# A change to a kernel

A Trainium2 kernel in raw Bass. Each change is traced through the code before it is run; then its result is given, and at the end why.

## The inputs

From the reference program:

~~~python
D_MODEL = 1024
BATCH = 1
SEQ = 512
DEPTH = 1
GRID_W = 64
CTX_LEN = 256
M_HEADS = 8
M_QK_DIM = 64
M_V_DIM = 128
M_QK = M_HEADS * M_QK_DIM
M_V = M_HEADS * M_V_DIM
M_CHUNK = 64
H_HEADS = 8
H_K_DIM = 128
H_V_DIM = 128
H_K = H_HEADS * H_K_DIM
H_V = H_HEADS * H_V_DIM
H_CHUNK = 16
FFN_HIDDEN = 2816
N_MOD = 9
EPS = 1e-6
PROJ_SIZES = (M_QK, M_QK, M_V, M_V, 2 * M_HEADS, 2 * M_HEADS,
              H_K, 2 * H_K, H_V, H_V, D_MODEL, D_MODEL)
ATTN_HEADS = 8
KV_HEADS = 2
HEAD_DIM = 64
Q_PER_KV = ATTN_HEADS // KV_HEADS
ATTN_WIDTH = ATTN_HEADS * HEAD_DIM
KV_WIDTH = KV_HEADS * HEAD_DIM
SSM_WIDTH = D_MODEL - ATTN_WIDTH
SSM_GROUP = 16
SSM_GROUPS = SSM_WIDTH // SSM_GROUP
SSM_STATE = 64
CMP_BLOCK = 32
CMP_STRIDE = 16
CMP_HIDDEN = 256
SEL_BLOCK = 64
SEL_TOPN = 16
WINDOW = 512
Q_BLOCK = 128
FORCE_SCORE = 1.0e4
ROPE_THETA = 10000.0
FFN_DIM = 2816
CONV_WIDTH = 3
NORM_EPS = 1e-6
IN_WIDTH = ATTN_WIDTH + 6 * KV_WIDTH + 3 * ATTN_HEADS + SSM_WIDTH
def setup_inputs(seed=0):
    out = dict(first_inputs(seed))
    for name, value in second_inputs(seed + 1).items():
        if name != "x":
            out[name + "_2"] = value
    return out
def setup_inputs(seed=0):
    import zlib
    import numpy as np
    out = dict(_drawn_inputs(seed))
    spreads = {}
    factors = {'lam_re_2': 200.0,
     'lam_im_2': 32.24,
     'log_step_2': 38.008,
     'b_re_2': 36.68,
     'b_im_2': 38.072,
     'c_re_2': 37.624,
     'c_im_2': 37.152}
    for name, (base, spread) in spreads.items():
        noise = np.random.default_rng([zlib.crc32(name.encode()), seed]).standard_normal(out[name].shape)
        drawn = base * np.exp(spread * noise) if base else spread * noise
        out[name] = jnp.asarray(drawn.astype(out[name].dtype))
    for name, factor in factors.items():
        out[name] = (out[name] * factor).astype(out[name].dtype)
    return out
~~~

## The kernel

This version passes the check below. Parts that the changes do not touch are left out, as marked.

~~~python
import math
from contextlib import ExitStack
import numpy as np
import concourse.bass as bass
from concourse import mybir
F32 = mybir.dt.float32
FR = mybir.dt.float32r
U8 = mybir.dt.uint8
ALU = mybir.AluOpType
ACT = mybir.ActivationFunctionType
AX = mybir.AxisListType
D = 1024
KT = 8
TL = 512
TC = 256
# ... lines 16 to 19 left out
GR1 = (4, 4, 4, 4, 4, 2)
# ... lines 21 to 58 left out
CH = 8
NC = TL // CH
def shape_constants():
# ... lines 62 to 74 left out
    half = 32
# ... lines 76 to 186 left out
    vec = {
        "cc": np.stack([f["c"][0].reshape(8, 128).T, f["c_ctx"].reshape(8, 128).T], 2).reshape(128, 16),
        "c2": cols(f["c_2"][0]),
        "ada_b": cols(f["ada_b"][0]), "ada2_b": cols(f["b_ada_2"][0]),
        "g_ffn1": cols(f["ffn1_norm"][0]), "g_mix": cols(f["mix_norm"][0]),
        "g_ffn2": cols(f["ffn2_norm"][0]), "g_fin": cols(f["final_norm"]),
# ... lines 193 to 215 left out
    def of(self, *event):
        self.n += self.by
        if self.value.setdefault(event, self.n) != self.n:
            raise ValueError(f"{event} happens twice")
        return self.sem, self.by
    def at(self, *event):
        return self, self.value.get(event, 0)
# ... lines 223 to 230 left out
    def wait_ge(self, signal, value):
        if self.counting:
            return
        if value <= 0:
            raise ValueError(f"no such event of {signal.value}")
        if self.met.get(id(signal), 0) < value:
            self.met[id(signal)] = value
            self.e.wait_ge(signal.sem, value)
class Ring:
    def __init__(self, bufs):
        self.bufs, self.of = list(bufs), {}
# ... lines 242 to 244 left out
    def take(self, w, *key):
        i, events = self.free.pop(0)
        for signal, *event in events:
            w.wait_ge(*signal.at(*event))
        self.of[key] = i
        return self.bufs[i]
    def give(self, key, *events):
        self.free.append((self.of[key], events))
    def __call__(self, *key):
        return self.bufs[self.of.get(key, 0)]
def mm(e, out, l, r, st, sp):
    return e.matmul(out, l, r, start=st, stop=sp)
# ... lines 257 to 271 left out
def build(nc, dr, out_dram, ctx):
    signals, rings = [], []
    def sig(name, by=1):
        signals.append(Signal(ctx.enter_context(nc.semaphore(name)), by))
# ... lines 276 to 296 left out
    def rows(ap, k):
        return ap.rearrange("p (k t) -> p k t", k=k)
# ... lines 299 to 303 left out
    X = al("x", KT * TL)
    xv = rows(X, KT)
# ... lines 306 to 314 left out
    YT = al("yt", 512)
    base = len(held)
    def vec(n):
        o, c = VOFF[n]
        return VECS[:, o:o + c]
# ... lines 320 to 327 left out
    modv = mod.rearrange("p (f c) -> p f c", c=2)
# ... lines 329 to 331 left out
    h1l, h1c, h2l = [sm(8) for _ in range(3)]
# ... lines 333 to 339 left out
    def m1(i, c=0):
        return modv[:, 8 * i:8 * i + 8, c]
    def m2(i):
        return mod2[:, 8 * i:8 * i + 8]
    XC = al("xc", KT * TC)
    xcv = rows(XC, KT)
# ... lines 346 to 356 left out
    HALF = (TL + TC) // 2
    FORMS = ("P1", "P2", "P3", "P5", "P7", "P6", "P4")
    NF = 4 * HALF
    FXH = al("fh", 7 * NF, FR)
    FXL = al("fl", 7 * NF, FR)
    back_to(len(held) - 1)
    FXF = al("ff", 7 * NF)
    def form(z, P):
        o = NF * FORMS.index(P)
        return z[:, o:o + NF]
# ... lines 367 to 370 left out
    f1_hid = pair("h", max(GR1), TL + TC)
    NOP = 7
    OPH = [al("oh", 512, FR) for _ in range(5)]
    OPL = [al("ol", 512, FR) for _ in range(5)]
# ... lines 375 to 381 left out
    T_W = YT[:, 0:HALF]
    masks = CSTS[:, COFF["rmF"][0]:NCST]
    T_U = [masks[:, HALF * i:HALF * i + HALF] for i in range(2)]
    T_V = masks[:, 2 * HALF:3 * HALF]
# ... lines 386 to 446 left out
    DN = [sm(2) for _ in range(2)]
# ... lines 448 to 472 left out
    A1 = al("a1", 1024)
# ... lines 474 to 547 left out
    banks = ring([p[:, :] for p in PS])
# ... lines 549 to 552 left out
    setup = sig("setup")
# ... lines 554 to 557 left out
    mvV = sig("mv_dve")
# ... lines 559 to 561 left out
    siluA, gateV, gateP = sig("ffn_silu"), sig("ffn_gate"), sig("ffn_gate_pool")
    hidA, hidP = sig("ffn_hid_hi"), sig("ffn_hid_lo")
# ... lines 564 to 566 left out
    def weight(key):
# ... lines 568 to 595 left out
    def act_square(e, w, name, src, T, k, sq, gain=1.0):
# ... lines 597 to 677 left out
    def amp(e, w, name, g, sc, dst):
        e.scalar_tensor_tensor(out=dst, in0=sc, scalar=1.0, in1=g, op0=ALU.add, op1=ALU.mult).then_inc(*setup.of(name))
    def half(e, w, name, v, dst):
        e.tensor_scalar(dst, v, 0.5, None, ALU.mult).then_inc(*setup.of(name))
# ... lines 682 to 728 left out
    def dve_start(e, w):
        w.wait_ge(*ld.at("vec"))
        e.memset(eps, EPS).then_inc(*setup.of("eps"))
        e.tensor_tensor(mx, lbl[:, :, 0, :], lbl[:, :, 1, :], ALU.max).then_inc(*setup.of("lb_max"))
        w.wait_ge(*setup.at("lb_max"))
        e.tensor_tensor(e0, lbl[:, :, 0, :], mx, ALU.subtract).then_inc(*setup.of("lb_sub0"))
        e.tensor_tensor(e1, lbl[:, :, 1, :], mx, ALU.subtract).then_inc(*setup.of("lb_sub1"))
        w.wait_ge(*smallA.at("e1"))
        w.wait_ge(*setup.at("lb_sub1"))
        e.tensor_tensor(mx, e0, e1, ALU.add).then_inc(*setup.of("lb_sum"))
        w.wait_ge(*setup.at("lb_sum"))
        e.reciprocal(mx, mx).then_inc(*setup.of("lb_inv"))
        w.wait_ge(*setup.at("lb_inv"))
        e.tensor_tensor(lb, e0, mx, ALU.mult).then_inc(*setup.of("lb"))
        w.wait_ge(*setup.at("lb"))
        e.tensor_scalar(olb, lb, -1.0, 1.0, ALU.mult, ALU.add).then_inc(*setup.of("olb"))
# ... lines 745 to 750 left out
        e.tensor_tensor(modv[:, 0:16, :], banks("rowT")[:, 0:32].rearrange("p (f c) -> p f c", c=2),
                        vec("ada_b")[:, 0:16].unsqueeze(2).to_broadcast([128, 16, 2]), ALU.add).then_inc(*setup.of("mod"))
        w.wait_ge(*setup.at("mod"))
        amp(e, w, "a1l", vec("g_ffn1"), m1(1), a1l)
        amp(e, w, "a1c", vec("g_ffn1"), m1(1, 1), a1c)
    MV = [("adat", u, 2 if u < 20 else 1) for u in range(8, 36)]
    MV_1 = len(MV)
    MV += [("adat2", u, 1) for u in range(24)]
    cbL, cbA = [sig(f"cb{i}", 16) for i in range(2)], sig("cb_act")
    def dve_mv(e, w, n):
        if n >= len(MV):
            return
        name, u, nv = MV[n]
        ap, there = weight((name, u, 2048))
        w.wait_ge(*cbA.at("c2" if n >= MV_1 else "c"))
        w.wait_ge(*there)
        for j in range(2):
            wv = ap[:, 1024 * j:1024 * j + 1024]
            f = 2 * u + j
            for c in range(nv):
                dst = modv[:, f, c:c + 1] if name == "adat" else mod2[:, f:f + 1]
                v = CB2 if name == "adat2" else CB[c]
                if c + 1 < nv and n + j:
# ... lines 774 to 786 stand in the diff
        e.tensor_tensor(modv[:, 24:40, 1], modv[:, 24:40, 1], vec("ada_b")[:, 24:40], ALU.add).then_inc(*setup.of("mod_c"))
        w.wait_ge(*setup.at("mod_c"))
        amp(e, w, "aml", vec("g_mix"), m1(4), aml)
        amp(e, w, "amc", vec("g_mix"), m1(4, 1), amc)
        amp(e, w, "a2l", vec("g_ffn2"), m1(7), a2l)
        half(e, w, "h2l", m1(8), h2l)
    def dve_mv_second(e, w):
        w.wait_ge(*mvV.at(len(MV) - 1, 1, 0))
        e.tensor_tensor(mod2, mod2, vec("ada2_b"), ALU.add).then_inc(*setup.of("mod2"))
        w.wait_ge(*setup.at("mod2"))
# ... lines 797 to 803 left out
    def split_hi(e, w, key, half_):
# ... lines 805 to 807 left out
        e.activation(hi[:, 0:key[2]], ap, ACT.Copy).then_inc(*hiA.of(key))
# ... lines 809 to 813 left out
    def split_hi1(e, w, key, high):
# ... lines 815 to 817 left out
        e.activation(hi[:, 0:key[2]], ap, ACT.Copy).then_inc(*hiA.of(key))
# ... lines 819 to 821 left out
    def split_lo1(e, w, key, high):
        ap, there = weight(key)
        w.wait_ge(*hiA.at(key))
        e.tensor_tensor(below(key), ap, high(key)[:, 0:key[2]].bitcast(F32), ALU.subtract).then_inc(*loV.of(key))
# ... lines 826 to 855 left out
        for i, ((name, src, T, gain, shift, rs, hi, lo), k) in enumerate(norm_seq(parts)):
# ... lines 857 to 865 left out
        for x, name, src, T, sq, gain, free in F.more["then"]:
            dve_square(e, w, name, T, m, sq)
    def pe_then(e, w, F):
        for x, name, src, T, sq, gain, free in F.more["then"]:
# ... lines 870 to 879 left out
            if F.more.get("tables") and F.tiles[i][0] == "in":
# ... lines 881 to 883 left out
    def act_ffn(e, w, F):
        hh_, hl_ = F.hid
        for i, (kind, n, q, j, key) in enumerate(F.tiles):
            if 2 <= i + 1 < len(F.tiles):
                split_hi(e, w, F.tiles[i + 1][4], F.more["half"])
            if F.more.get("tables") and i == 1:
                act_tables(e, w, 0)
                w.wait_ge(*cbL[1].at("c2"))
                e.activation(CB2, CB2, ACT.Silu).then_inc(*cbA.of("c2"))
# ... lines 893 to 902 left out
            for x, (xh, xl, T) in enumerate(F.xs):
                if F.more["gate"] == "swiglu":
                    w.wait_ge(*upP.at(F.name, j, 0, x))
                    s = F.more["sil"].take(w, F.name, j, x)
                    e.activation(s[:, 0:T], banks(F.name, j, 0, x)[:, 0:T], ACT.Silu).then_inc(*siluA.of(F.name, j, x))
# ... lines 908 to 942 left out
        for i, (kind, n, q, j, key) in enumerate(F.tiles):
            if 2 <= i + 1 < len(F.tiles):
                split_lo(e, w, F.tiles[i + 1][4], F.more["half"])
# ... lines 946 to 983 left out
                        e.scalar_tensor_tensor(out=dst[:, m, :], in0=banks(F.name, n, "dn", m, x)[:, o:o + T],
                                               scalar=g[:, m:m + 1], in1=dst[:, m, :], op0=ALU.mult,
                                               op1=ALU.add).then_inc(*accV.of(F.name, n, m, event))
                dve_second_rows(e, w, F, i)
    def pool_ffn(e, w, F):
        hh_, hl_ = F.hid
        for kind, n, q, j, key in F.tiles:
# ... lines 991 to 993 left out
            for x, (xh, xl, T) in enumerate(F.xs):
                if F.more["gate"] == "swiglu":
                    s = F.more["sil"](F.name, j, x)[:, 0:T]
                else:
                    zb, ub = F.more["bufs"]
                    s = ub(j, 0)
                    w.wait_ge(*siluA.at(F.name, j, x))
# ... lines 1001 to 1003 left out
                e.tensor_tensor(hl_[:, q, o:o + T], s, hh_[:, q, o:o + T].bitcast(F32),
                                ALU.subtract).then_inc(*hidP.of(F.name, j, x))
                o += T
    def pe_ffn(e, w, F):
# ... lines 1008 to 1013 left out
        def first_out(n, nk, wh, wl):
# ... lines 1015 to 1018 left out
            for ks in (range(nk - 1), (nk - 1,)):
                for y in range(2):
                    c = slice(128 * y, 128 * y + 128)
                    for x in range(len(F.xs)):
                        o, T = bounds[x]
                        b = banks(F.name, n, "dn", y, x)[:, 0:T]
                        for k in ks:
                            w.wait_ge(*hidP.at(F.name, sum(F.groups[:n]) + k, x))
# ... lines 1027 to 1030 left out
        kind, n, q, j, key = F.tiles[0]
        wh, wl = [rows(p, KT) for p in F.more["half"](key)]
        w.wait_ge(*loV.at(key))
        for x, (xh, xl, T) in enumerate(F.xs):
            for y in range(2):
                banks.take(w, F.name, j, y, x)
            for k in range(KT):
                for norm in F.more["norm"][x]:
                    w.wait_ge(*nlV.at(norm, k))
# ... lines 1040 to 1046 left out
        for i, (kind, n, q, j, key) in enumerate(F.tiles):
# ... lines 1048 to 1055 left out
            for y in range(2):
                c = slice(128 * y, 128 * y + 128)
                o = 0
                for x, (xh, xl, T) in enumerate(F.xs):
# ... lines 1060 to 1066 left out
                    elif kind == "out":
                        name = (F.name, n, "dn", 2 * q + y, x)
                        b = banks.take(w, *name)[:, 0:T]
                        for k in range(nk):
                            w.wait_ge(*hidP.at(F.name, sum(F.groups[:n]) + k, x))
                            m = pe_group3(e, b, wh, wl, c, hh_[:, :, o:o + T], hl_[:, :, o:o + T], k, k == 0, k == nk - 1)
                        m.then_inc(*dnP.of(F.name, n, 2 * q + y, x))
                        banks.give(name, (accV, F.name, n, 2 * q + y, F.more["emptied"][x]))
                    o += T
            if kind == "in" and F.more.get("tables"):
# ... lines 1077 to 1091 stand in the diff
    PARTS1 = [x for t in F1.tiles for x in parts1(t)]
# ... lines 1093 to 1102 stand in the diff
    def place(x):
        return PLACE1[x] % NOP
    def emptied1(w, x):
        i = PLACE1[x] - NOP
# ... lines 1107 to 1113 stand in the diff
        kind, j, P, *_ = x
        if kind == "in":
            if P not in PLAIN:
                return rows(OPF[place(x)], 4)
            k, c = PLAIN[P]
            return rows(weight(("f1i", j, 2048))[0], KT)[:, k:k + 4, c:c + 128]
        g = GR1[j]
        c = x[3]
        return weight(("f1o", 4 * j + P, 256 * g))[0][:, 512 * c:512 * c + 512]
    def here1(w, x):
        kind, j, P, *_ = x
        w.wait_ge(*weight(("f1i", j, 2048) if kind == "in" else ("f1o", 4 * j + P, 256 * GR1[j]))[1])
    def shaped(z, x):
        return rows(z[place(x)], 4) if x[0] == "in" else z[place(x)]
    def act_high1(e, w, x):
        if x[0] == "in" and x[2] not in PLAIN:
            w.wait_ge(*f1V.at("weight sum", x))
        else:
            here1(w, x)
            emptied1(w, x)
        e.activation(shaped(OPH, x), raw1(x), ACT.Copy).then_inc(*f1A.of("weight high", x))
    def dve_low1(e, w, x):
        w.wait_ge(*f1A.at("weight high", x))
        e.tensor_tensor(shaped(OPL, x), raw1(x), shaped(OPH, x).bitcast(F32), ALU.subtract).then_inc(*f1V.of("weight low", x))
    def dve_sum1(e, w, j, P):
        x = ("in", j, P)
        v = rows(weight(("f1i", j, 2048))[0], KT)
        a11, a12, a21, a22 = v[:, 0:4, 0:128], v[:, 4:8, 0:128], v[:, 0:4, 128:256], v[:, 4:8, 128:256]
        here1(w, x)
        emptied1(w, x)
        if P == "P5":
            a, b, op = a21, a22, ALU.add
        elif P == "P6":
            w.wait_ge(*f1V.at("weight sum", ("in", j, "P5")))
            a, b, op = raw1(("in", j, "P5")), a11, ALU.subtract
        elif P == "P3":
            w.wait_ge(*f1V.at("weight sum", ("in", j, "P6")))
            a, b, op = a12, raw1(("in", j, "P6")), ALU.subtract
        else:
            a, b, op = a11, a21, ALU.subtract
        e.tensor_tensor(raw1(x), a, b, op).then_inc(*f1V.of("weight sum", x))
    def sp_ffn1(e, w):
        def get(tile):
            load(e, w, tile[4], (f1V, "weight low", parts1(tile)[-1]))
        get(F1.tiles[0])
        get(F1.tiles[1])
        e.dma_start(CB[0], dr["crow"][:, 0:1024]).then_inc(*cbL[0].of("c"))
        e.dma_start(CB[1], dr["crow"][:, 1024:2048]).then_inc(*cbL[1].of("ctx"))
        for i in range(len(F1.tiles)):
            for c in range(FIRST1[i], FIRST1[i] + UNITS1[i]):
                name, u, nv = MV[c]
                load(e, w, (name, u, 2048), (mvV, c, 1, nv - 1))
# ... lines 1166 to 1172 stand in the diff
    def act_form(e, w, P, src):
        e.activation(form(FXH, P), form(FXF, src), ACT.Copy).then_inc(*f1A.of("form high", P))
    def act_norm1(e, w):
        def full(i):
            (name, src, T, gain, shift, rs), k = x_seq[i]
            y, b = ybuf1[i % 3], shift[:, k:k + 1]
            w.wait_ge(*f1V.at("scaled", name, k))
            if name == "x":
                e.activation(stage(k, 0), y[:, 0:HALF], ACT.Identity, bias=b).then_inc(*f1A.of("filled", "first", k))
# ... lines 1182 to 1218 stand in the diff
            if i >= 3:
                w.wait_ge(*f1A.at("filled", x_seq[i - 3][0][0], x_seq[i - 3][1]))
# ... lines 1221 to 1275 stand in the diff
        q = j - sum(GR1[:n])
        if n:
            w.wait_ge(*dnP.at("f1", n - 1, 7, 1))
        w.wait_ge(*gateV.at("f1", j, half))
        e.activation(hh_[:, q, HALF * half:HALF * half + HALF], T_V if half else T_W, ACT.Copy).then_inc(*hidA.of("f1", j, half))
    def act_ffn1(e, w):
        act_norm1(e, w)
        w.wait_ge(*cbL[0].at("c"))
        w.wait_ge(*cbL[1].at("ctx"))
        for v in CB:
            e.activation(v, v, ACT.Silu).then_inc(*cbA.of("c" if v is CB[1] else "first"))
        for i, (kind, n, q, j, key) in enumerate(F1.tiles):
            after = parts1(F1.tiles[i + 1]) if i + 1 < len(F1.tiles) else []
# ... lines 1289 to 1295 stand in the diff
                    w.wait_ge(*gateV.at("f1", j - 2, 0))
                e.activation(T_U[j % 2], banks("f1", j, "P1")[:, 0:HALF], ACT.Copy).then_inc(*f1A.of("copied", j, "P1"))
                high(*after[1:3])
                w.wait_ge(*f1V.at("combined", j, "C11"))
                e.activation(T_W, T_W, ACT.Silu).then_inc(*siluA.of("f1", j, 0))
                high(*after[3:5])
                w.wait_ge(*f1V.at("combined", j, "C12"))
                e.activation(T_V, T_V, ACT.Silu).then_inc(*siluA.of("f1", j, 1))
                high(*after[5:6])
                act_high_hid(e, w, j, 1)
                high(*after[6:7])
                act_high_hid(e, w, j, 0)
            else:
# ... lines 1309 to 1313 left out
                high(*after)
        for key in HGK[0:2]:
            split_hi1(e, w, key, hg_hi)
        act_then(e, w, F1, 3)
    def dve_ffn1(e, w):
        w.wait_ge(*setup.at("a1c"))
        dve_norm1(e, w)
        for i, (kind, n, q, j, key) in enumerate(F1.tiles):
            after = parts1(F1.tiles[i + 1]) if i + 1 < len(F1.tiles) else []
            sums = bool(after) and after[0][0] == "in"
            u = list(range(FIRST1[i], FIRST1[i] + UNITS1[i]))
# ... lines 1325 to 1332 stand in the diff
                for x in some:
                    dve_low1(e, w, x)
            def added(P):
                if sums:
                    dve_sum1(e, w, after[0][1], P)
# ... lines 1338 to 1343 stand in the diff
                added("P5")
                units(u[1:])
                w.wait_ge(*f1A.at("copied", j, "P1"))
                if j:
                    w.wait_ge(*hidP.at("f1", j - 1, 0))
                joined("P2", "C11", T_W, t_u)
                low(*after[1:2])
                added("P6")
                if sums:
                    low(*after[2:3])
                w.wait_ge(*f1V.at("combined", j, "C11"))
                joined("P6", "U2", t_u, t_u)
                if j:
                    w.wait_ge(*hidA.at("f1", j - 1, 1))
                    w.wait_ge(*hidP.at("f1", j - 1, 1))
                w.wait_ge(*f1V.at("combined", j, "U2"))
# ... lines 1360 to 1362 left out
                w.wait_ge(*f1V.at("combined", j, "V"))
                if j:
                    w.wait_ge(*gateV.at("f1", j - 1, 1))
# ... lines 1366 to 1370 left out
                w.wait_ge(*f1V.at("combined", j, "C22"))
# ... lines 1372 to 1374 left out
                w.wait_ge(*siluA.at("f1", j, 1))
                e.tensor_tensor(T_V, T_V, T_Y, ALU.mult).then_inc(*gateV.of("f1", j, 1))
                if sums:
                    low(*after[5:6])
                w.wait_ge(*f1V.at("combined", j, "U3"))
                joined("P4", "C21", t_u, t_u, ALU.subtract)
                w.wait_ge(*siluA.at("f1", j, 0))
                w.wait_ge(*f1V.at("combined", j, "C21"))
                e.tensor_tensor(T_W, T_W, t_u, ALU.mult).then_inc(*gateV.of("f1", j, 0))
# ... lines 1384 to 1393 left out
            else:
                low(*after)
                units(u[0:1])
            if n == LAST1 and q == 3:
                for key in HGK[0:2]:
                    split_lo1(e, w, key, hg_hi)
            for m in (2 * q, 2 * q + 1):
                if n == LAST1 and q and m < 7:
                    for k in (2 * q - 2, 2 * q - 1) if m % 2 == 0 else ():
                        dve_then(e, w, F1, k)
# ... lines 1404 to 1410 stand in the diff
                    e.scalar_tensor_tensor(out=dst[:, m, :], in0=banks("f1", n, "dn", m, x)[:, o:o + T],
                                           scalar=g[:, m:m + 1], in1=dst[:, m, :], op0=ALU.mult,
                                           op1=ALU.add).then_inc(*accV.of("f1", n, m, event))
            if sums:
                added("P3")
                low(*after[3:7])
            units(u[1:])
    def pool_ffn1(e, w):
        hh_, hl_ = f1_hid
        for kind, n, q, j, key in F1.tiles:
            if kind == "in":
                for half in (1, 0):
                    c = slice(HALF * half, HALF * half + HALF)
                    w.wait_ge(*hidA.at("f1", j, half))
                    e.tensor_tensor(hl_[:, q, c], T_V if half else T_W, hh_[:, q, c].bitcast(F32),
                                    ALU.subtract).then_inc(*hidP.of("f1", j, half))
    def pe_ffn1(e, w):
        hh_, hl_ = f1_hid
        def product(j, P):
            x = ("in", j, P)
            b = banks.take(w, "f1", j, P)
# ... lines 1432 to 1444 stand in the diff
                    if P == "P1":
                        banks.give(("f1", j, P), (f1A, "copied", j, P))
                    else:
                        banks.give(("f1", j, P), (f1V, "combined", j, read[P]))
                continue
            xs = parts1(F1.tiles[i])
            w.wait_ge(*f1V.at("weight low", xs[-1]))
# ... lines 1452 to 1460 stand in the diff
            def done(y, x, m):
                m.then_inc(*dnP.of("f1", n, 2 * q + y, x))
                banks.give(("f1", n, "dn", 2 * q + y, x), (accV, "f1", n, 2 * q + y, F1.more["emptied"][x]))
            four = [(y, x) for y in range(2) for x in range(2)]
            if q == 0:
                for y, x in four:
                    banks.take(w, "f1", n, "dn", y, x)
                for y, x in four:
                    for k in range(j - 1):
                        step(y, x, k)
# ... lines 1471 to 1494 left out
    def act_mix(e, w):
# ... lines 1496 to 1499 left out
        for k in range(KT):
            src, dst = columns(xms, x1h, k)
            w.wait_ge(*nmV.at("mx", k))
            e.activation(dst, src, ACT.Identity, bias=m1(3)[:, k:k + 1]).then_inc(*pmA.of(k))
# ... lines 1504 to 1510 left out
    def dve_mix(e, w):
        w.wait_ge(*end1[0].at(*end1[1:]))
        w.wait_ge(*setup.at("h2l"))
        w.wait_ge(*statA.at("mx", "exp"))
        for k in range(KT + 1):
# ... lines 1516 to 1518 left out
            if k:
                src, hi = columns(xms, x1h, k - 1)
# ... lines 1521 to 1578 left out
    FILL = [("whf", 0, "l", "b0", 0), ("whf", 0, "l", "b0", 1), ("whf", 0, "c", "b0", 2), ("whf", 1, "l", "b1", 0),
# ... lines 1580 to 1673 left out
    def act_hgrn(e, w):
        for item, *a in HG:
            if item == "fill":
                h, p = a
                name, half_, which, dst, part = FILL[p]
# ... lines 1679 to 1872 left out
    def pe_hgrn(e, w):
        def square(o, l, r, c, st=True, sp=True):
            return mm(e, o[:, 128 * c:128 * c + 128], l, r, st, sp)
        def first():
# ... lines 1877 to 1889 left out
        for item, *a in HG:
            if item == "fill":
                h, p = a
                name, half_, which, dst, part = FILL[p]
# ... lines 1894 to 2175 left out
    NTB = [XC[:, 516:774], XC[:, 774:1032]]
# ... lines 2177 to 2239 left out
    def dve_scan(e, w):
        split_lo1(e, w, MGK[0], mg_hi)
        for item, n in ML[2:]:
# ... lines 2243 to 2253 left out
            elif item == "div":
                for hf in range(2):
                    nt, dn = NTB[hf], DN[hf]
# ... lines 2257 to 2548 left out
    def act_tables(e, w, j):
# ... lines 2550 to 2557 left out
        jt, step = tab_step(j)
# ... lines 2559 to 2580 left out
    def dve_tables(e, w, j):
# ... lines 2582 to 2584 left out
        if j == 0:
# ... lines 2586 to 2592 left out
            tt(t1, s5c["ph"].unsqueeze(2).to_broadcast(wide), powers, ALU.mult).then_inc(*tbV.of("phm"))
            tt(t0, s5c["ls"].unsqueeze(2).to_broadcast(wide), powers, ALU.mult).then_inc(*tbV.of("lsm"))
# ... lines 2595 to 2601 left out
        jt, step = tab_step(j)
# ... lines 2603 to 2608 left out
        if step == 0:
            if jt == 0:
# ... lines 2611 to 2613 left out
                tt(p, p, T5[:, 0:288].unsqueeze(1).to_broadcast([128, 4, 288]), ALU.mult).then_inc(*tbV.of("pow"))
# ... lines 2615 to 2632 left out
            full = [128, 8, CH, 16]
# ... lines 2634 to 2643 left out
            tt(A1, A1, T5[:, 0:1024], ALU.add).then_inc(*tbV.of(jt, "A"))
# ... lines 2645 to 2668 left out
    def pe_tables(e, w, j):
        WP, WQ, CA, c, s, mg = s5_table(T5)
        jt, step = tab_step(j)
# ... lines 2672 to 2680 left out
        if step == 2:
            for v in range(2):
                b = banks.take(w, "tk", jt, v)
                w.wait_ge(*tbV.at(jt, "CA"))
                for g in range(4):
                    m = mm(e, b[0:16, 128 * g:128 * g + 128], BM[:, 4 * v + g, :],
                           CA[:, 4 * v + g, 0:CH, :].rearrange("p m c -> p (m c)"), True, True)
                m.then_inc(*tbP.of(jt, "K", v))
                banks.give(("tk", jt, v), (tbA, jt, "K", v))
    nfV, finV = sig("last_norm"), sig("last_norm_sum")
# ... lines 2691 to 2698 stand in the diff
    end2 = (accV, "f2", len(GR2) - 1, 7, 0)
    endN = (nfV, "fin", 7)
    def act_ffn2(e, w):
        w.wait_ge(*statP.at("n2"))
        act_rsqrt(e, w, "n2", banks("n2"), TL, D, f2_tmp[4])
        act_norm3(e, w, f2_parts, f2_tmp[0:3])
        w.wait_ge(*nlV.at("n2", KT - 1))
        act_ffn(e, w, F2)
        w.wait_ge(*statP.at("fin"))
        act_rsqrt(e, w, "fin", banks("fin"), TL, D, f2_tmp[4])
    def dve_ffn2(e, w):
        w.wait_ge(*endG[0].at(*endG[1:]))
        dve_norm3(e, w, f2_parts, f2_tmp[0:3])
        w.wait_ge(*nlV.at("n2", KT - 1))
# ... lines 2713 to 2716 left out
        e.tensor_tensor(f2_tmp[5], banks("b2"), f2_tmp[4], ALU.mult).then_inc(*finV.of("sum"))
        w.wait_ge(*finV.at("sum"))
# ... lines 2719 to 2730 left out
    def sp_b2(e, w):
# ... lines 2732 to 2740 left out
        w.wait_ge(*rpV.at(5, "sum"))
# ... lines 2742 to 2757 left out
    def act_proj(e, w):
        def first_parts(r):
            w.wait_ge(*rpV.at(r, "add"))
            for h in range(2):
                E, hi, lo = stacked(r, h)
                e.activation(hi, roped(r)[1][E, :], ACT.Copy).then_inc(*hqA.of(r, h))
        for r, name in enumerate(ROPE):
# ... lines 2765 to 2767 left out
            if r >= 2:
                w.wait_ge(*rpV.at(r - 2, "sum"))
# ... lines 2770 to 2777 left out
        for i in range(2):
            w.wait_ge(*prP.at("s", i))
            e.activation(rows(us[:, i, :], CH), banks("pr", "s", i).rearrange("p (k t) -> p t k", t=CH), ACT.Copy).then_inc(*usA.of(i))
        b2_half.give((B2K[4],), (prP, "s", 1))
        w.wait_ge(*rpV.at(6, "sum"))
# ... lines 2783 to 2788 left out
        for i in range(2, 4):
            w.wait_ge(*prP.at("s", i))
            e.activation(rows(us[:, i, :], CH), banks("pr", "s", i).rearrange("p (k t) -> p t k", t=CH), ACT.Copy).then_inc(*usA.of(i))
# ... lines 2792 to 2820 left out
                e.tensor_tensor(x1, x1, x2_, ALU.add).then_inc(*rpV.of(r, "add"))
# ... lines 2822 to 2824 left out
                    e.tensor_tensor(lo, x1[E, :], hi.bitcast(F32), ALU.subtract).then_inc(*rpV.of(r, "sum" if h else 0))
# ... lines 2826 to 2957 left out
    AU = [(n // 8, n % 8, 128 * (n // 8 + 1)) for n in range(32)]
# ... lines 2959 to 3150 left out
                    e.tensor_reduce(r, scv, AX.X, ALU.add).then_inc(*cmV.of(n, "sum"))
# ... lines 3152 to 3437 left out
    F3 = Ffn("f3", "f3i", "f3o", GR2, [(*f3_x, TL)], f3_hid, gate="conv", half=f3_half, conv=(cw, vec("conv_b")),
             bufs=(ring(ZB), ring(UB)), into=[(0, 0, TL, xv, m2(5), 0)], emptied=(0,),
             norm=(("n3",),), then=[(0, "out", xv, TL, Q3, None, None)])
# ... lines 3441 to 3551 left out
~~~

## The check

Each version is built for the chip and then run in the instruction-level simulator with its race detector on. The run must end, and the outputs must be finite and agree with the reference within bounds. A version can fail by a data race, a semaphore race, a deadlock, NaN or inf, wrong values, a read of memory that it has not written, or a refusal by the build. The simulator fills memory that was never written with NaN and refuses most reads of bytes that still belong to an earlier tile.

## Change 1, to the kernel above

~~~diff
--- before.py
+++ after.py
@@ -774,13 +774,15 @@
                     w.wait_ge(*(mvV.at(n, 0, 0) if j else mvV.at(n - 1, 1, 0)))
                 e.scalar_tensor_tensor(out=JUNK if c + 1 < nv else wv, in0=wv, scalar=1.0, in1=v, op0=ALU.mult,
                                        op1=ALU.mult, accum_out=dst).then_inc(*mvV.of(n, j, c))
-    def dve_mv_first(e, w):
-        w.wait_ge(*mvV.at(3, 1, 1))
-        e.tensor_tensor(modv[:, 16:24, :], modv[:, 16:24, :],
-                        vec("ada_b")[:, 16:24].unsqueeze(2).to_broadcast([128, 8, 2]), ALU.add).then_inc(*setup.of("mod_1"))
-        w.wait_ge(*setup.at("mod_1"))
-        half(e, w, "h1l", m1(2), h1l)
-        half(e, w, "h1c", m1(2, 1), h1c)
+    def dve_mv_first(e, w, c):
+        f = slice(16 + 2 * c, 18 + 2 * c)
+        m = slice(2 * c, 2 * c + 2)
+        w.wait_ge(*mvV.at(c, 1, 1))
+        e.tensor_tensor(modv[:, f, :], modv[:, f, :], vec("ada_b")[:, f].unsqueeze(2).to_broadcast([128, 2, 2]),
+                        ALU.add).then_inc(*setup.of("mod_1", c))
+        w.wait_ge(*setup.at("mod_1", c))
+        e.tensor_scalar(h1l[:, m], modv[:, f, 0], 0.5, None, ALU.mult).then_inc(*setup.of("h1l", c))
+        e.tensor_scalar(h1c[:, m], modv[:, f, 1], 0.5, None, ALU.mult).then_inc(*setup.of("h1c", c))
     def dve_mv_end(e, w):
         w.wait_ge(*mvV.at(MV_1 - 1, 1, 0))
         e.tensor_tensor(modv[:, 24:72, 0], modv[:, 24:72, 0], vec("ada_b")[:, 24:72], ALU.add).then_inc(*setup.of("mod_l"))
@@ -1077,15 +1079,16 @@
                 pe_tables(e, w, j)
         pe_then(e, w, F)
     F1 = Ffn("f1", "f1i", "f1o", GR1, [(None, None, HALF)] * 2, f1_hid,
-             into=[(0, 0, HALF, xv[:, :, 0:HALF], h1l, "first"), (1, 0, TL - HALF, xv[:, :, HALF:TL], h1l, 0),
-                   (1, TL - HALF, TC, xcv, h1c, 1)],
-             emptied=("first", 1),
+             into=[(0, 0, TL, xv, h1l, 0), (1, 0, TC, xcv, h1c, 1)], emptied=(0, 1),
              then=[(0, "mx", xv, TL, Q1X, None, None), (1, "mc", xcv, TC, Q1C, None, None)])
     end1 = (accV, "f1", len(GR1) - 1, 7, 1)
     LAST1 = len(GR1) - 1
-    PLAIN = {"P1": (0, 0), "P2": (4, 0), "P4": (4, 128)}
+    PLAIN = {"P1": (0, 0), "P2": (4, 0), "P4": (4, 128), "A0": (0, 0), "A1": (4, 0), "U0": (0, 128), "U1": (4, 128)}
+    WHOLE1 = 2
     def order1(j):
-        return ("P1", "P2", "P5", "P6", "P7", "P3", "P4") if j else ("P1", "P2", "P5", "P7", "P3", "P6", "P4")
+        if j < WHOLE1:
+            return ("A0", "U0", "A1", "U1")
+        return ("P1", "P2", "P5", "P6", "P7", "P3", "P4")
     def parts1(tile):
         kind, n, q, j, key = tile
         return [("in", j, P) for P in order1(j)] if kind == "in" else [("out", n, q, c) for c in range((j + 1) // 2)]
@@ -1093,10 +1096,12 @@
     PLACE1 = {x: i for i, x in enumerate(PARTS1)}
     UNITS1 = []
     for kind_, n_, q_, *_r in F1.tiles:
-        if kind_ == "in":
-            UNITS1.append(1)
+        if n_ == 0:
+            UNITS1.append(1 if (kind_, q_) in (("in", 3), ("out", 0), ("out", 1), ("out", 2)) else 0)
+        elif n_ < 3:
+            UNITS1.append(1 if kind_ == "out" else 0)
         else:
-            UNITS1.append(1 if q_ == 1 and n_ < 4 or q_ == 3 and n_ < 2 else 0)
+            UNITS1.append(1 if n_ < LAST1 else 0)
     FIRST1 = [sum(UNITS1[:i]) for i in range(len(UNITS1))]
     assert sum(UNITS1) == MV_1 and max(GR1) == 4
     f1P, f1A, f1V = sig("f1_product"), sig("f1_act"), sig("f1_dve")
@@ -1107,7 +1112,7 @@
         if i >= 0:
             kind, n, q, *_ = PARTS1[i]
             if kind == "in":
-                w.wait_ge(*f1P.at(n, q))
+                w.wait_ge(*f1P.at(n, *((("AU".index(q[0]), 1) if n < WHOLE1 and q[1] == "1" else (q,)))))
             else:
                 w.wait_ge(*dnP.at("f1", n, 2 * q + 1, 1))
     def raw1(x):
@@ -1166,7 +1171,12 @@
             if i + 2 < len(F1.tiles):
                 get(F1.tiles[i + 2])
     x_parts = [("x", xv, TL, a1l, m1(0), RSL), ("c", xcv, TC, a1c, m1(0, 1), RSC)]
-    x_seq = [(part, k) for part in x_parts for k in range(KT)]
+    x_seq = [(part, k) for k in range(KT) for part in x_parts]
+    def normed(z, k, h):
+        if h and k < 4:
+            return f1_hid[z][:, 2 + k // 2, HALF * (k % 2):HALF * (k % 2) + HALF]
+        P = "P3" if h else ("P1", "P2")[k // 4]
+        return rows(form((FXH, FXL)[z], P), 4)[:, k % 4, :]
     def stage(k, h):
         P = (("P5", "P7"), ("P4", "P6"))[k // 4][h]
         return rows(form(FXF, P), 4)[:, k % 4, :]
@@ -1182,37 +1192,28 @@
                 e.activation(stage(k, 1)[:, 0:TL - HALF], y[:, HALF:TL], ACT.Identity, bias=b).then_inc(*f1A.of("filled", name, k))
             else:
                 e.activation(stage(k, 1)[:, TL - HALF:HALF], y[:, 0:TC], ACT.Identity, bias=b).then_inc(*f1A.of("filled", name, k))
-        def high(P):
-            act_high1(e, w, ("in", 0, P))
-        high("P1")
-        for i in range(4):
-            full(i)
-        w.wait_ge(*f1A.at("filled", "first", 3))
-        act_form(e, w, "P1", "P5")
-        for i in range(4, 8):
-            full(i)
-        w.wait_ge(*f1A.at("filled", "first", 7))
-        act_form(e, w, "P2", "P4")
-        high("P2")
-        for i in range(8, 12):
-            full(i)
-        high("P5")
-        for i in range(12, 16):
-            full(i)
-        w.wait_ge(*f1A.at("filled", "c", 7))
-        act_form(e, w, "P3", "P6")
-        w.wait_ge(*f1V.at("form sum", "P5"))
-        act_form(e, w, "P5", "P5")
-        high("P7")
-        w.wait_ge(*f1V.at("form sum", "P7"))
-        act_form(e, w, "P7", "P7")
-        high("P3")
-        high("P6")
-        w.wait_ge(*f1V.at("form sum", "P6"))
-        act_form(e, w, "P6", "P6")
-        high("P4")
-        w.wait_ge(*f1V.at("form sum", "P4"))
-        act_form(e, w, "P4", "P4")
+        def high(j, *some):
+            for P in some:
+                act_high1(e, w, ("in", j, P))
+        high(0, "A0", "U0")
+        for k in range(KT):
+            full(2 * k)
+            full(2 * k + 1)
+            for h, name in ((0, "first"), (1, "c")):
+                w.wait_ge(*f1A.at("filled", name, k))
+                e.activation(normed(0, k, h), stage(k, h), ACT.Copy).then_inc(*f1A.of("normed high", k, h))
+            if k == 1:
+                high(0, "A1", "U1")
+            if k == 6:
+                high(1, "A0", "U0")
+        high(1, "A1", "U1")
+        for P in ("P5", "P7", "P6", "P4"):
+            w.wait_ge(*f1V.at("form sum", P))
+            act_form(e, w, P, P)
+            if P == "P5":
+                high(2, "P1", "P2")
+            if P == "P7":
+                high(2, "P5")
     def dve_norm1(e, w):
         def scaled(i):
             (name, src, T, gain, shift, rs), k = x_seq[i]
@@ -1221,55 +1222,45 @@
             w.wait_ge(*statA.at(name, "exp"))
             e.scalar_tensor_tensor(out=ybuf1[i % 3][:, 0:T], in0=src[:, k, :], scalar=gain[:, k:k + 1], in1=rs[:, 0:T],
                                    op0=ALU.mult, op1=ALU.mult).then_inc(*f1V.of("scaled", name, k))
-        def low(P, src):
+        def normed_low(k):
+            for h in range(2):
+                w.wait_ge(*f1A.at("normed high", k, h))
+                e.tensor_tensor(normed(1, k, h), stage(k, h), normed(0, k, h).bitcast(F32),
+                                ALU.subtract).then_inc(*f1V.of("normed low", k, h))
+        def low(P):
             w.wait_ge(*f1A.at("form high", P))
-            e.tensor_tensor(form(FXL, P), form(FXF, src), form(FXH, P).bitcast(F32), ALU.subtract).then_inc(*f1V.of("form low", P))
+            e.tensor_tensor(form(FXL, P), form(FXF, P), form(FXH, P).bitcast(F32), ALU.subtract).then_inc(*f1V.of("form low", P))
         def diff(P, a, b):
             e.tensor_tensor(form(FXF, P), form(FXF, a), form(FXF, b), ALU.subtract).then_inc(*f1V.of("form sum", P))
-        def weights(P):
-            dve_low1(e, w, ("in", 0, P))
-        for i in range(4):
-            scaled(i)
-        weights("P1")
-        scaled(4)
-        scaled(5)
-        low("P1", "P5")
-        scaled(6)
-        scaled(7)
-        weights("P2")
-        scaled(8)
-        scaled(9)
-        low("P2", "P4")
-        for i in range(10, 14):
-            scaled(i)
-        dve_sum1(e, w, 0, "P5")
-        w.wait_ge(*f1A.at("filled", "c", 3))
-        w.wait_ge(*f1V.at("form low", "P1"))
+        def weights(j, *some):
+            for P in some:
+                dve_low1(e, w, ("in", j, P))
+        for k in range(KT):
+            scaled(2 * k)
+            scaled(2 * k + 1)
+            if k == 0:
+                weights(0, "A0", "U0")
+            else:
+                normed_low(k - 1)
+            if k == 2:
+                weights(0, "A1", "U1")
+        normed_low(KT - 1)
+        weights(1, "A0", "U0", "A1", "U1")
         diff("P5", "P7", "P5")
-        scaled(14)
-        scaled(15)
-        dve_sum1(e, w, 0, "P7")
-        dve_sum1(e, w, 0, "P6")
-        w.wait_ge(*f1A.at("filled", "c", 7))
         diff("P7", "P6", "P7")
-        weights("P5")
-        low("P3", "P6")
-        dve_sum1(e, w, 0, "P3")
         w.wait_ge(*f1V.at("form sum", "P5"))
-        w.wait_ge(*f1V.at("form low", "P3"))
         diff("P6", "P6", "P5")
+        low("P5")
+        weights(2, "P1", "P2")
         w.wait_ge(*f1V.at("form sum", "P6"))
-        low("P5", "P5")
-        weights("P7")
-        w.wait_ge(*f1V.at("form low", "P2"))
         diff("P4", "P6", "P4")
-        low("P7", "P7")
-        weights("P3")
-        weights("P6")
+        dve_sum1(e, w, 2, "P5")
+        dve_sum1(e, w, 2, "P6")
+        weights(2, "P5")
+        low("P7")
         w.wait_ge(*f1V.at("form sum", "P4"))
-        low("P6", "P6")
-        weights("P4")
-        low("P4", "P4")
+        low("P6")
+        low("P4")
     def act_high_hid(e, w, j, half):
         hh_, hl_ = f1_hid
         n = next(i for i in range(len(GR1)) if j < sum(GR1[:i + 1]))
@@ -1289,7 +1280,20 @@
             def high(*some):
                 for x in some:
                     act_high1(e, w, x)
-            if kind == "in":
+            if kind == "in" and j < WHOLE1:
+                if j == WHOLE1 - 1:
+                    high(*after[3:5])
+                for half in range(2):
+                    w.wait_ge(*f1P.at(j, 0, half))
+                    if j:
+                        w.wait_ge(*hidP.at("f1", j - 1, half))
+                    e.activation(T_V if half else T_W, banks("f1", j, 0, half)[:, 0:HALF],
+                                 ACT.Silu).then_inc(*siluA.of("f1", j, half))
+                for half in range(2):
+                    act_high_hid(e, w, j, half)
+                if j == WHOLE1 - 1:
+                    high(*after[5:7])
+            elif kind == "in":
                 high(*after[0:1])
                 w.wait_ge(*f1P.at(j, "P1"))
                 if j >= 2:
@@ -1325,8 +1329,8 @@
             def units(some):
                 for c in some:
                     dve_mv(e, w, c)
-                    if c == 3:
-                        dve_mv_first(e, w)
+                    if c < 4:
+                        dve_mv_first(e, w, c)
                     if c == MV_1 - 1:
                         dve_mv_end(e, w)
             def low(*some):
@@ -1338,6 +1342,19 @@
             def joined(P, event, out, a, op=ALU.add):
                 w.wait_ge(*f1P.at(j, P))
                 e.tensor_tensor(out, a, banks("f1", j, P)[:, 0:HALF], op).then_inc(*f1V.of("combined", j, event))
+            if kind == "in" and j < WHOLE1:
+                if j == WHOLE1 - 1:
+                    added("P7")
+                    added("P3")
+                    low(*after[3:5])
+                for half in range(2):
+                    t = T_V if half else T_W
+                    w.wait_ge(*siluA.at("f1", j, half))
+                    w.wait_ge(*f1P.at(j, 1, half))
+                    e.tensor_tensor(t, t, banks("f1", j, 1, half)[:, 0:HALF], ALU.mult).then_inc(*gateV.of("f1", j, half))
+                if j == WHOLE1 - 1:
+                    low(*after[5:7])
+                continue
             if kind == "in":
                 t_u = T_U[j % 2]
                 low(*after[0:1])
@@ -1404,7 +1421,7 @@
                 if n == LAST1 and m == 7:
                     dve_then(e, w, F1, 6)
                 for x, o, T, dst, g, event in F1.more["into"]:
-                    w.wait_ge(*setup.at("h1c"))
+                    w.wait_ge(*setup.at("h1c", m // 2))
                     w.wait_ge(*dnP.at("f1", n, m, x))
                     if n:
                         w.wait_ge(*accV.at("f1", n - 1, m, event))
@@ -1432,13 +1449,48 @@
             wh, wl = rows(OPH[place(x)], 4), rows(OPL[place(x)], 4)
             xh, xl = rows(form(FXH, P), 4), rows(form(FXL, P), 4)
             w.wait_ge(*f1V.at("weight low", x))
-            if j == 0:
-                w.wait_ge(*f1V.at("form low", P))
+            if j == WHOLE1:
+                w.wait_ge(*f1V.at("normed low", KT - 1, 1) if P in ("P1", "P2", "P3") else f1V.at("form low", P))
             for k in range(4):
                 m = pe_group3(e, b[:, 0:HALF], wh, wl, slice(0, 128), xh, xl, k, k == 0, k == 3)
             m.then_inc(*f1P.of(j, P))
         read = {"P2": "C11", "P5": "V", "P6": "U2", "P7": "U3", "P3": "C12", "P4": "C21"}
+        def whole(j):
+            b = {}
+            for y in range(2):
+                for h in range(2):
+                    b[y, h] = banks.take(w, "f1", j, y, h)[:, 0:HALF]
+            def step(y, h, k):
+                x = ("in", j, ("A0", "A1", "U0", "U1")[2 * y + k // 4])
+                w.wait_ge(*f1V.at("weight low", x))
+                if j == 0:
+                    w.wait_ge(*f1V.at("normed low", k, h))
+                wh, wl = rows(OPH[place(x)], 4)[:, k % 4, :], rows(OPL[place(x)], 4)[:, k % 4, :]
+                mm(e, b[y, h], wh, normed(0, k, h), k == 0, False)
+                mm(e, b[y, h], wh, normed(1, k, h), False, False)
+                m = mm(e, b[y, h], wl, normed(0, k, h), False, k == KT - 1)
+                if k == KT - 1:
+                    m.then_inc(*f1P.of(j, y, h))
+                elif k == 3 and h:
+                    m.then_inc(*f1P.of(j, "AU"[y] + "0"))
+            if j == 0:
+                for k in range(KT):
+                    for h in range(2):
+                        for y in range(2):
+                            step(y, h, k)
+            else:
+                for ks in (range(4), range(4, KT)):
+                    for y in range(2):
+                        for h in range(2):
+                            for k in ks:
+                                step(y, h, k)
+            for h in range(2):
+                banks.give(("f1", j, 0, h), (siluA, "f1", j, h))
+                banks.give(("f1", j, 1, h), (gateV, "f1", j, h))
         for i, (kind, n, q, j, key) in enumerate(F1.tiles):
+            if kind == "in" and j < WHOLE1:
+                whole(j)
+                continue
             if kind == "in":
                 for P in order1(j):
                     product(j, P)
@@ -1452,9 +1504,10 @@
             def step(y, x, k):
                 at = place(xs[k // 2])
                 wh, wl = rows(OPH[at], 2), rows(OPL[at], 2)
-                c, t = slice(128 * y, 128 * y + 128), slice(HALF * x, HALF * x + HALF)
-                b = banks("f1", n, "dn", 2 * q + y, x)[:, 0:HALF]
-                w.wait_ge(*hidP.at("f1", sum(GR1[:n]) + k, x))
+                c, t = slice(128 * y, 128 * y + 128), (slice(0, TL), slice(TL, TL + TC))[x]
+                b = banks("f1", n, "dn", 2 * q + y, x)[:, 0:(TL, TC)[x]]
+                w.wait_ge(*hidP.at("f1", sum(GR1[:n]) + k, 0))
+                w.wait_ge(*hidP.at("f1", sum(GR1[:n]) + k, 1))
                 mm(e, b, wh[:, k % 2, c], hh_[:, k, t], k == 0, False)
                 mm(e, b, wh[:, k % 2, c], hl_[:, k, t], False, False)
                 return mm(e, b, wl[:, k % 2, c], hh_[:, k, t], False, k == j - 1)
@@ -2691,8 +2744,14 @@
     B2K = [("w2q", 0, 2048), ("w2q", 1, 2048), ("w2k", 0, 2048), ("w2c", 0, 2048), ("w2s", 0, 2048), ("w2s", 1, 2048),
            ("w2vg", 0, 1120), ("w2vg", 1, 1120)]
     sil2 = ring(f2_tmp[0:3])
+    PER2 = {5: 2, 6: 1, 9: 2, 10: 2, 11: 2, 12: 2, 14: 2, 15: 1, 19: 1, 20: 2, 21: 2, 22: 2, 23: 2, 24: 1}
+    ROWS2, c = {}, MV_1
+    for i, n in PER2.items():
+        ROWS2[i] = range(c, c + n)
+        c += n
+    assert c == len(MV)
     F2 = Ffn("f2", "f2i", "f2o", GR2, [(*f2_x, TL)], f2_hid, gate="swiglu", half=f2_half, sil=sil2, into=[(0, 0, TL, xv, h2l, 0)], emptied=(0,),
-             norm=(("n2",),), tables=True, rows2={i: (MV_1 + i - 3,) for i in range(3, 27)},
+             norm=(("n2",),), tables=True, rows2=ROWS2,
              then=[(0, "fin", xv, TL, Q2[0], None, None),
                    (0, "b2", xv, TL, Q2[1], vec("g_fin"), (finV, "sum"))])
     f2_parts = [("n2", xv, TL, a2l, m1(6), f2_tmp[4], *f2_x)]
~~~

### Trace

1. The hunks, in order.
- `dve_mv_first` is split per unit `c`: `modv[:, 16+2c:18+2c]`, `h1l`/`h1c` pairs, events `("mod_1", c)`, `("h1l", c)`, `("h1c", c)`.
- `F1` `into`: two parts of `TL` and `TC` columns. `PLAIN` gains A0, A1, U0, U1; `WHOLE1 = 2`; `order1` gives four parts for j < 2.
- `UNITS1` is redistributed.
- `emptied1`: new `f1P` event names.
- `x_seq` interleaves x and c. `normed()` places the h = 1 halves in `f1_hid` rows 2, 3 and in form P3.
- `act_norm1`, `dve_norm1`: rewritten, with events "normed high" and "normed low".
- `act_ffn1`, `dve_ffn1`: branches for j < 2 on `T_W`, `T_V`; wait on `("h1c", m // 2)`.
- `pe_ffn1`: `whole(j)` takes four banks; the out `step` is 512 or 256 columns wide.
- `PER2`/`ROWS2` for F2.

2. Counts. `MV_1` = 28 (u from 8 to 35). `UNITS1`: group 0 gives 4, groups 1 and 2 give 4 out tiles each, groups 3 and 4 give 8 each, group 5 none: 4+8+16 = 28. `PER2` sums to 2+1+2+2+2+2+2+1+1+2+2+2+2+1 = 24 = `len(MV) - MV_1`. Both asserts hold. The reader of `rows2` is left out.

3. `h1c` before use. Units 0 to 3 belong to (in,3), (out,0), (out,1), (out,2). Out tile q needs `("h1c", q)`. Unit q runs one tile earlier, through `units(u[0:1])` in the out branch; for (in,3) the calling line is left out. `mvV.at(c, 1, 1)` exists because nv = 2 for u < 20. `h1l[:, m]` precedes `h1c` in the Vector queue, and the Trainium skill, "PSUM — Partial Sum Buffer", calls that queue strict FIFO, so the `h1c` event covers both. The inputs wait on `("mod_1", c)`.

4. Places, with `NOP = 7`. Tile 0 holds 0–3. Tile 1 holds 4, 5, 6, 0 (A0, U0, A1, U1). Tile 2: P1→1, P2→2, P5→3, P6→4, P7→5, P3→6, P4→0. `emptied1` waits as follows.
- (1,U1) on (0,A0): `f1P.at(0,"A0")`, raised at `k == 3 and h`.
- (2,P1) on (0,U0): `(0,"U0")`.
- (2,P2) on (0,A1): `(0,0,1)`. (2,P5) on (0,U1): `(0,1,1)`.
- (2,P6) on (1,A0), (2,P7) on (1,U0), (2,P3) on `(1,0,1)`, (2,P4) on `(1,1,1)`.
In both loop orders h = 1 is the last reader of each part, and MATMULs complete in program order by the PSUM page. Every event named exists.

5. Does a cycle form? In `dve_norm1`, `dve_sum1(2,"P6")` waits `f1P(1,"A0")`. PE needs weight low (1,A0), issued earlier on DVE, and four banks beyond the four of tile 0. Tile 0's banks come back only after silu in `act_ffn1`, which lies behind "form sum" P4 and so behind `diff("P4")`, issued before the sums. The gates, however, lie behind `dve_norm1`. The definition of `PS` is left out; with the 8 banks of PSUM in the ring, tile 1 takes the other four and needs only their earlier release. ACT `high(2,"P5")` waits "weight sum" P5, which DVE issues without needing a later ACT event. In `act_ffn1` j = 1, `high(after[3:5])` = P6, P7 waits on sums issued at the start of DVE j = 1, behind gate 0, behind silu 0. `added("P3")` needs `f1P(1,0,1)`, which PE reaches unaided. No cycle appears in the printed lines.

6. `stage` and `ybuf1`. `scaled(i)` waits `("filled", name, k)` of entry i−3, which still names the user of `ybuf1[i % 3]`. `stage(k,1)` gets 128 columns from x and 256 from c; the wait on `("filled","c",k)` has a higher `f1A` count than `("filled","x",k)`. `normed_low` waits "normed high". Both reads are covered.

7. In-place diffs after `normed_low`. `diff("P5","P7","P5")` overwrites `FXF` P5, read by "normed high" k 0–3 and by `normed_low(0..3)`. DVE has waited "normed high" (7,1), which covers ACT's reads. For DVE's own reads: place of (1,U1) waits only PE, but ACT `high(1,"U1")` waited `f1P(0,"A0")`, which followed "normed low" (3,1); DVE waits that weight high in `weights(1, ...)`. The P5 and P7 overwrites are thus ordered behind the reads by "normed high" and `normed_low` through a chain. `diff("P6")` waits "form sum" P5, later on `f1V` than `normed_low(7)`, so P6 and P4 are covered. `diff("P6")` writes P6, which `diff("P7","P6","P7")` read just before, with only "form sum" P5 waited; the old code had "form low" P3 between them. This is a write after a read on one in-order queue. The skill's warning concerns read-after-write; it does not say that the reverse order fails. The point stays a risk.

8. `normed` in `f1_hid` rows 2, 3. For k = 0..3: row 2 columns 0:384 and 384:768, then row 3. Width 768 = `TL + TC` fits. PE reads them in `whole(0)` and `whole(1)`. Their high parts are overwritten by `act_high_hid`, row 2 at j = 2 and row 3 at j = 3, after `gateV("f1",j,half)`, which follows products of tile j, later in PE order than `whole(1)`; the low parts are overwritten by pool, which waits `hidA`. Tile 2's products use P1, P2 (h = 0) and P3 (h = 1, k ≥ 4), matching the old forms, and wait "normed low" (7,1). What occupied `f1_hid` earlier is left out; the first write waits on "filled", behind `statA`.

9. `T_W`, `T_V` in tiles 0 and 1. Silu j = 0 writes, gate waits `siluA` and `f1P(j,1,half)`, hid high waits `gateV`, pool waits `hidA`. Silu j = 1 waits `hidP(0,half)`. Pool runs half 1 first, ACT makes half 0 first; pool still finishes both without needing ACT j = 1. Tile 2's DVE waits `hidP(1,0)` before C11 and `hidA`/`hidP(1,1)` later. ACT at j = 2 waits `gateV("f1",0,0)` before `T_U[0]`. Silu and gate read different banks.

10. `whole` arithmetic. Each bank has its own group, `start` at k = 0, `stop` on the third matmul of k = 7; 384 fp32 fit one bank. Index `2*y + k//4` picks A0, A1, U0, U1, with offsets (0,0), (4,0), (0,128), (4,128): y = 0 is the silu side, as C11 in the old code. h = 0 holds tokens 0:384, h = 1 holds x 384:512 then c, so hidden columns 0:512 are x and 512:768 are c. The out `step` slices match; 512 fp32 is exactly one bank. It waits both `hidP` halves. `emptied=(0, 1)` matches the `accV` events.

11. `T_V` and `T_U` overlay `masks`, written first now by the silu of tile 0, at about the same point as before. `CB` silu still precedes the loop, and units begin later.

12. Weighing. The asserts hold, event names exist, no wait cycle shows, and values follow the same layout. The open points are the same-queue overwrite of P6 in step 7 and the bank count in step 5. The riskiest new access is `normed` in `f1_hid` rows 2, 3, closed by `w.wait_ge(*gateV.at("f1", j, half))`. The version is expected to pass, with a race report the likeliest alternative.

Verdict before the run: it passes the check (chance of passing: 66 in 100).

### Result

The version passed the check. It also gave the right result on a Trainium2 chip.

## Why change 1 passed

A near version deadlocked:

~~~text
DeadlockException: Deadlock detected!
simulate(): machine quiescent with 49 timeline(s) still parked — deadlock:
  core 0 I-10322: parked on SemWait { wait: SyncWait { sync_type: semaphore, id: 140, ant_name: Some("f1_dve"), wait_mode: sem_ge_imm, wait_value: Some(56), wait_reg: None }, receive_overhead_ns: 29 }
  core 0 I-4030: parked on SemWait { wait: SyncWait { sync_type: semaphore, id: 139, ant_name: Some("f1_act"), wait_mode: sem_ge_imm, wait_value: Some(56), wait_reg: None }, receive_overhead_ns: 7 }
  core 0 I-85: parked on SemWait { wait: SyncWait { sync_type: semaphore, id: 140, ant_name: Some("f1_dve"), wait_mode: sem_ge_imm, 
~~~

From that version to this one:

~~~diff
--- before.py
+++ after.py
@@ -1282,4 +1282,6 @@
                     act_high1(e, w, x)
             if kind == "in" and j < WHOLE1:
+                if j == WHOLE1 - 1:
+                    high(*after[3:5])
                 for half in range(2):
                     w.wait_ge(*f1P.at(j, 0, half))
@@ -1291,5 +1293,5 @@
                     act_high_hid(e, w, j, half)
                 if j == WHOLE1 - 1:
-                    high(*after[3:7])
+                    high(*after[5:7])
             elif kind == "in":
                 high(*after[0:1])
~~~

The tightest place is the hand-over to tile 2 in the j = 1 branches. DVE issues `added("P7")`, `added("P3")`, `low(*after[3:5])` and only then the gate of tile 1, which waits `siluA.at("f1", j, half)`. `after[3:5]` is (2,P6), (2,P7), and `dve_low1` waits `f1A.at("weight high", x)`. ACT must therefore issue those two highs before it needs the gate. The line `high(*after[3:5])` ahead of the silu loop does that.

In the near version `high(*after[3:7])` stood behind `act_high_hid`, which waits `gateV.at("f1", j, half)`. With the same DVE order, ACT waits for the gate, the gate stands behind `low`, and `low` waits for a high behind that ACT wait. The rule: each engine meets its waits in the order its function writes them, so a producer placed behind a wait on its own consumer never runs. The order comes from the code; the Trainium skill, "PSUM — Partial Sum Buffer", calls the ScalarE and VectorE queues strict FIFO.

The message shows `I-4030` parked on `f1_act` at 56. The printed lines of `act_norm1` raise 55 `f1A` events, so 56 is "weight high" of (2,P6), which DVE waits for in `low(*after[3:5])`. `I-10322` is parked on `f1_dve` at 56: `dve_norm1` raises 53 `f1V` events and the two `added` calls make 55, so 56 is "weight low" of (2,P6), which `product` waits for on PE. The value that `I-85` waits for on `f1_dve` is cut off. The message names no engine and is cut before any `ffn_gate` wait. The near version on a chip: not run; the cycle does not depend on timing.

The trace in hindsight. Step 5 decided it by tracing `high(after[3:5])` against the sums, but it never named the reverse edge, DVE's `low(*after[3:5])` before the gate, which is the cycle that this line breaks. Step 12 named `f1_hid` as the riskiest place instead. Step 5 is false in placing both sums at the start of DVE j = 1: only the sum of P7 is issued there, and the sum of P6 is issued in `dve_norm1`. Step 11 is false for `T_U`: the silu of tile 0 writes `T_W` and `T_V`, and the printed lines first write `T_U` at j = 2.

Step 7 is right about P6: the old wait on "form low" P3, raised by `low("P3", "P6")` after `diff("P7", "P6", "P7")`, also covered that read of P6, which the new wait on "form sum" P5 does not. The run reports no race there.

Steps 3, 5, 8 and 11 rested on left-out lines (`PS`, the units call, earlier users of `f1_hid` and `masks`); the pass settles them for the check.

To carry over. When ACT and DVE exchange hi/lo halves through hand-placed waits and a branch is added for certain tiles, write both queues side by side and check each wait in both directions: every `high` that a `low` needs must stand before any ACT wait on a DVE event issued after that `low`.
